# A change to a kernel

A Trainium2 kernel in raw Bass. Each change is traced through the code before it is run; then its result is given, and at the end why.

## The inputs

From the reference program:

~~~python
D_MODEL = 1024
BATCH = 1
SEQ = 256
DEPTH = 2
N_MIXERS = 2
N_CONV_LAYERS = (DEPTH + 1) // 2
N_ATTN_LAYERS = DEPTH // 2
D_FF = 2816
CONV_WIDTH = 31
DIFF_HEAD_DIM = 64
N_DIFF_HEADS = D_MODEL // (2 * DIFF_HEAD_DIM)
Q_BLOCK = 128
EPS = 1e-6
kernel_name = "hybrid_conformer_conv_diff_attn_macaron"
_drawn_inputs = setup_inputs
def setup_inputs(seed: int = 0) -> dict:
    key = jax.random.key(seed)
    ks = jax.random.split(key, 24)
    D, F, W, H, d = D_MODEL, D_FF, CONV_WIDTH, N_DIFF_HEADS, DIFF_HEAD_DIM
    NC, NA = N_CONV_LAYERS, N_ATTN_LAYERS
    nrm = lambda k, shape, s: jax.random.normal(k, shape, jnp.float32) * s
    gain = lambda k, shape: 1.0 + nrm(k, shape, 0.02)
    return {
        "x": nrm(ks[0], (BATCH, SEQ, D), 1.0),
        "ffn_norm": gain(ks[1], (DEPTH, 2, D)),
        "ffn_w_in": nrm(ks[2], (DEPTH, 2, D, 2 * F), D ** -0.5),
        "ffn_w_out": nrm(ks[3], (DEPTH, 2, F, D), F ** -0.5),
        "mix_norm": gain(ks[4], (DEPTH, D)),
        "conv_w_in": nrm(ks[5], (NC, D, 2 * D), D ** -0.5),
        "conv_b_in": nrm(ks[6], (NC, 2 * D), 0.02),
        "conv_dw": nrm(ks[7], (NC, W, D), W ** -0.5),
        "conv_dw_b": nrm(ks[8], (NC, D), 0.02),
        "conv_ln_g": gain(ks[9], (NC, D)),
        "conv_ln_b": nrm(ks[10], (NC, D), 0.02),
        "conv_w_out": nrm(ks[11], (NC, D, D), D ** -0.5),
        "conv_b_out": nrm(ks[12], (NC, D), 0.02),
        "attn_w_qkv": nrm(ks[13], (NA, D, 3 * D), D ** -0.5),
        "attn_q_norm": gain(ks[14], (NA, d)),
        "attn_k_norm": gain(ks[15], (NA, d)),
        "attn_lq1": nrm(ks[16], (NA, d), 0.1),
        "attn_lk1": nrm(ks[17], (NA, d), 0.1),
        "attn_lq2": nrm(ks[18], (NA, d), 0.1),
        "attn_lk2": nrm(ks[19], (NA, d), 0.1),
        "attn_subln_g": gain(ks[20], (NA, 2 * d)),
        "attn_w_out": nrm(ks[21], (NA, D, D), D ** -0.5),
    }
def setup_inputs(seed=0):
    import zlib
    import numpy as np
    out = dict(_drawn_inputs(seed))
    spreads = {}
    factors = {'ffn_norm': 3.373,
     'mix_norm': 2.917,
     'conv_b_in': 3.73,
     'conv_ln_g': 3.484,
     'conv_ln_b': 3.742,
     'attn_q_norm': 7.459,
     'attn_k_norm': 7.827,
     'attn_subln_g': 6.488}
    for name, (base, spread) in spreads.items():
        noise = np.random.default_rng([zlib.crc32(name.encode()), seed]).standard_normal(out[name].shape)
        drawn = base * np.exp(spread * noise) if base else spread * noise
        out[name] = __import__('jax').numpy.asarray(drawn.astype(out[name].dtype))
    for name, factor in factors.items():
        out[name] = (out[name] * factor).astype(out[name].dtype)
    return out
~~~

## The kernel

This version passes the check below. Parts that the changes do not touch are left out, as marked.

~~~python
import math
from contextlib import ExitStack
import numpy as np
import concourse.bass as bass
from concourse import mybir
ALU = mybir.AluOpType
ACT = mybir.ActivationFunctionType
F32 = mybir.dt.float32
F32R = mybir.dt.float32r
AX_X = mybir.AxisListType.X
P = 128
D = 1024
T = 256
TT = T // P
KT = D // P
F = 2816
W = 31
PAD = W - 1
H = 8
DH = 64
EPS = 1e-6
DEPTH = 2
LAMBDA_INIT = 0.8 - 0.6 * math.exp(-0.3 * 1)
FAR = 1e36
CH = 256
FCH = F // CH
BANK = 512
UNIT = 2048
HALF = UNIT // 2
RAW = 3
# ... lines 31 to 36 stand in the diff
UNIT0, CHUNK0, FFN0 = [], [], []
_u = _c = _f = 0
for _kind, _, _, _chunks in STAGES:
    UNIT0.append(_u)
    CHUNK0.append(_c)
    FFN0.append(_f)
    _u += 2 * _chunks + SECOND[_kind]
    _c += _chunks
# ... lines 45 to 51 stand in the diff
def trunk(nc, x, ffn_norm, ffn_w_in, ffn_w_out, mix_norm, conv_w_in, conv_b_in, conv_dw, conv_dw_b,
          conv_ln_g, conv_ln_b, conv_w_out, conv_b_out, attn_w_qkv, attn_q_norm, attn_k_norm,
          attn_lq1, attn_lk1, attn_lq2, attn_lk2, attn_subln_g, attn_w_out, shape_consts, out):
    with ExitStack() as ctx:
        def sb(name, shape, dt=F32):
            return ctx.enter_context(nc.sbuf_tensor(name, shape, dt))
        def sem(name):
            return ctx.enter_context(nc.semaphore(name))
# ... lines 60 to 62 left out
        xs = sb("xs", [P, TT, D])
        xg = sb("xg", [P, TT, D])
        gain = sb("gain", [P, 2, D])
        a_hi = sb("a_hi", [P, KT, T], F32R)
        a_lo = sb("a_lo", [P, KT, T], F32R)
        h_hi = sb("h_hi", [P, 2, 2, T], F32R)
        h_lo = sb("h_lo", [P, 2, 2, T], F32R)
        hs = sb("hs", [P, 2, TT, CH])
        hid, sil = hs[:, 0, :, :], hs[:, 1, :, :]
        junk = sb("junk", [P, 2, BANK], mybir.dt.bfloat16)
        consts = sb("consts", [P, P + 2 * P])
        ident = consts[:, 0:P]
        dist = consts[:, P:3 * P]
        ss = sb("ss", [P, 6, TT, 2])
        rstd = sb("rstd", [P, 6, TT])
        msq = sb("msq", [P, 6, TT])
        exponent = sb("exponent", [P, 8])
        mix = sb("mix", [P, MIX])
        acc = ctx.enter_context(nc.psum_tensor("acc", [P, 4, BANK], F32))
        pg = ctx.enter_context(nc.psum_tensor("pg", [P, 2, BANK], F32))
        pt = ctx.enter_context(nc.psum_tensor("pt", [P, 2, BANK], F32))
# ... lines 84 to 107 stand in the diff
        qT = mix[:, at:at + H * T].rearrange("p (h n) -> p h n", h=H)
        at += H * T
        kT = mix[:, at:at + H * T].rearrange("p (h n) -> p h n", h=H)
# ... lines 111 to 130 left out
        raw_ready = [sem(f"raw_ready{i}") for i in range(RAW)]
        hi_done = sem("hi_done")
        lo_done = sem("lo_done")
# ... lines 134 to 139 stand in the diff
        turned = sem("turned")
        a_hi_done = sem("a_hi_done")
        a_lo_done = sem("a_lo_done")
        ss_done = sem("ss_done")
        mean_done = sem("mean_done")
        power_done = sem("power_done")
# ... lines 146 to 148 left out
        chunk_out = sem("chunk_out")
        hid_turned = sem("hid_turned")
        h_hi_done = sem("h_hi_done")
        h_lo_done = sem("h_lo_done")
# ... lines 153 to 159 stand in the diff
        u_turned = sem("u_turned")
        pad_zero = sem("pad_zero")
# ... lines 162 to 168 stand in the diff
        s_lo_done = sem("s_lo_done")
        at_loaded = sem("at_loaded")
        lam_sum = sem("lam_sum")
# ... lines 172 to 184 left out
        on_done = sem("on_done")
        on_turned = sem("on_turned")
# ... lines 187 to 192 stand in the diff
                return ffn_w_in[layer, which].rearrange("(k p) n -> p k n", p=P), F
            if kind == "conv":
                return conv_w_in[0].rearrange("(k p) n -> p k n", p=P), D
# ... lines 196 to 201 left out
        def _(sp):
# ... lines 203 to 205 left out
            def load_first(s, n, c, part, i=0):
# ... lines 207 to 210 left out
                for g in range(2):
                    if apart is not None:
                        sp.dma_start(dst[:, :, g * CH:(g + 1) * CH],
                                     src[:, rows, bass.ds(c * CH + g * apart, CH)]).then_inc(raw_ready[n % RAW], 16)
# ... lines 215 to 248 left out
            for half in range(2):
                for t in range(TT):
                    sp.wait_ge(x_ready, 4 * 5 + 2 * half + t + 1)
                    sp.dma_start(out[0, t * P:(t + 1) * P, half * BANK:(half + 1) * BANK],
                                 xs[:, t, half * BANK:(half + 1) * BANK]).then_inc(out_stored, 16)
            sp.wait_ge(out_stored, 16 * 4)
# ... lines 255 to 271 stand in the diff
            for n, (kind, a, t) in enumerate(POWERS):
                src, dst = {"turn": lambda: (msq[:, a, :], rstd[:, a, :]), "ln": lambda: (ln_v, ln_r),
                            "qk": lambda: (grp[:, t, :], grr[:, t, :]), "out": lambda: (grp[:, a, :], grr[:, a, :])}[kind]()
                pool.wait_ge(mean_done, n + 1)
                nc.gpsimd.tensor_tensor(dst, src, exponent[:, 0:src.shape[-1]], ALU.pow).then_inc(power_done, 1)
                if kind == "turn" and a < 4:
                    pool.wait_ge(xg_ready, 4 * (a + 1))
                    load_gain(a + 2)
                if kind == "turn" and a == CONV:
# ... lines 281 to 286 stand in the diff
                        for c in range(2):
                            for b, v in enumerate((attn_q_norm, attn_k_norm)):
# ... lines 289 to 291 left out
                    for b, v in enumerate((attn_lq1, attn_lk1, attn_lq2, attn_lk2)):
                        pool.dma_start(lam4[:, b, :], v[0].partition_broadcast(P)).then_inc(at_loaded, 16)
        @block.tensor
        def _(pe):
            def unit_ready(n, i=0):
                pe.wait_ge(lo_done, 2 * (n + 1) + i * 2 * RING)
            def products(dst, stat_hi, stat_lo, moves, first, last, begins, ends=None):
                for j, (m_hi, _) in enumerate(moves):
                    mm = pe.matmul(dst[j], stat_hi, m_hi, start=first, stop=False)
                    if begins and j == 0:
                        mm.then_inc(unit_begun, 1)
# ... lines 303 to 308 left out
            def first_unit(n, part, banks, hooks=(), i=0):
                unit_ready(n, i)
                hi, lo = w_hi[n % RING], w_lo[n % RING]
                for k in range(4):
                    if k < len(hooks) and hooks[k] is not None:
                        hooks[k]()
                    kt = 4 * part + k
                    cols = slice(k * BANK, (k + 1) * BANK)
                    for t in range(TT):
                        tok = slice(t * P, (t + 1) * P)
                        end = kt == KT - 1
                        products([banks[t]], a_hi[:, kt, tok], a_lo[:, kt, tok], [(hi[:, cols], lo[:, cols])],
                                 kt == 0, end, k == 0 and t == 0, chunk_done if end else None)
# ... lines 322 to 342 left out
            def turn(r, half):
                for t in range(TT):
                    pe.wait_ge(xg_ready, 4 * r + 2 * half + t + 1)
                    if half:
                        pe.wait_ge(a_lo_done, 4 * r + t + 1)
                    for k in range(4):
                        mm = pe.transpose(pt[:, t, k * P:(k + 1) * P],
                                          xg[:, t, half * BANK + k * P:half * BANK + (k + 1) * P], ident)
# ... lines 351 to 361 stand in the diff
                        for t in range(TT):
                            mm = pe.transpose(pt[:, 0, (2 * k + t) * P:(2 * k + t + 1) * P],
                                              hid[:, t, k * P:(k + 1) * P], ident)
                    mm.then_inc(hid_turned, 1)
                def hidden_ready(c, i=0):
                    pe.wait_ge(h_lo_done, FCH * f + c + 1 + i * 2)
                def left(slot):
# ... lines 369 to 379 stand in the diff
                    hidden_ready(c - 1, i)
                    second_unit(n + 2, left((c - 1) % 2), first, False, lambda: turn_hidden(c, i), i)
# ... lines 382 to 390 left out
            def conv(s):
                u, c0 = UNIT0[s], CHUNK0[s]
                chunks = STAGES[s][3]
                def turn_u(c):
                    pe.wait_ge(chunk_out, 2 * (c0 + c + 1))
                    if c >= 2:
                        pe.wait_ge(u_placed, c - 1)
                    for k in range(2):
                        for t in range(TT):
                            mm = pe.transpose(pt[:, c % 2, (2 * k + t) * P:(2 * k + t + 1) * P],
                                              hid[:, t, k * P:(k + 1) * P], ident)
                    mm.then_inc(u_turned, 1)
                turn(s, 0)
                a_ready(s, 0)
                for c in range(chunks):
                    banks = [(acc if c % 2 else pg)[:, t, :] for t in range(TT)]
                    if c >= 2:
                        pe.wait_ge(chunk_out, 2 * (c0 + c - 1))
                    mid = (lambda: turn(s, 1)) if c == 0 else (lambda: turn_u(c - 1))
                    first_unit(u + 2 * c, 0, banks, (None, None, mid))
# ... lines 411 to 432 stand in the diff
                    pe.wait_ge(s_lo_done, w + 1)
                    second_unit(u + 2 * chunks + w, a_left(w), w == 0, w == KT // 2 - 1)
            def attn(s):
                u, c0 = UNIT0[s], CHUNK0[s]
                def turn_q(c):
                    for t in range(TT):
# ... lines 439 to 441 left out
                        for k in range(4):
                            mm = pe.transpose(pt[:, t, k * P:(k + 1) * P],
                                              xg[:, 0, t * BANK + k * P:t * BANK + (k + 1) * P], ident)
                        mm.then_inc(q_turned, 1)
# ... lines 446 to 532 left out
        def _(act):
            def round_half(n, half, i=0):
                if half == 0:
                    act.wait_ge(raw_ready[n % RAW], 32 * (n // RAW + 1) + i * (32 * RING // RAW))
                    if n >= RING:
                        act.wait_ge(unit_begun, n - RING + 2 + i * RING)
                cols = slice(half * HALF, (half + 1) * HALF)
                nc.scalar.copy(w_hi[n % RING][:, cols], raw[n % RAW][:, cols]).then_inc(hi_done, 1)
            def tick(n, i=0, mid=None):
                if n + AHEAD < UNITS:
                    round_half(n + AHEAD, 0, i)
                if mid is not None:
                    mid()
                if n + AHEAD < UNITS:
                    round_half(n + AHEAD, 1, i)
            def turn(r, half):
                for t in range(TT):
                    act.wait_ge(turned, 4 * r + 2 * half + t + 1)
                    nc.scalar.copy(a_hi[:, 4 * half:4 * half + 4, t * P:(t + 1) * P],
                                   pt[:, t, :].rearrange("p (k n) -> p k n", k=4)).then_inc(a_hi_done, 1)
                for t in range(TT):
                    if r == 0:
                        act.wait_ge(x_loaded, 32)
                    else:
                        act.wait_ge(x_ready, 4 * (r - 1) + 2 * half + t + 1)
                    if 4 * r + 2 * half + t >= 2:
                        act.wait_ge(ss_done, 4 * r + 2 * half + t - 1)
                    nc.scalar.activation(junk[:, t, :], xs[:, t, half * BANK:(half + 1) * BANK], ACT.Square,
                                         accum_out=ss[:, r, t, half:half + 1]).then_inc(ss_done, 1)
            def ffn(s):
                f, u, c0 = FFN0[s], UNIT0[s], CHUNK0[s]
# ... lines 564 to 577 stand in the diff
                tick(u + 2, 0, lambda: hidden(0))
                def chunk(c, i, skip_first):
# ... lines 580 to 595 left out
            def conv(s):
                u, c0 = UNIT0[s], CHUNK0[s]
# ... lines 598 to 628 stand in the diff
                u, c0 = UNIT0[s], CHUNK0[s]
                def squares(c):
                    for t in range(TT):
                        act.wait_ge(chunk_out, 2 * (c0 + c) + t + 1)
                        nc.scalar.activation(xg[:, 1, t * BANK:(t + 1) * BANK], vv[:, t, 0:BANK],
                                             ACT.Square).then_inc(sq_done, 1)
                def place_q(c):
                    dst, a = (qT, 0) if c % 2 == 0 else (kT, 1)
                    if c == 0:
                        act.wait_ge(at_loaded, 16 * 9)
                    for t in range(TT):
                        act.wait_ge(q_turned, 2 * c + t + 1)
                        nc.scalar.activation(dst[:, 4 * (c // 2):4 * (c // 2) + 4, t * P:(t + 1) * P],
                                             pt[:, t, :].rearrange("p (k n) -> p k n", k=4), ACT.Copy,
                                             scale=gq[:, a:a + 1]).then_inc(q_placed, 1)
# ... lines 644 to 680 left out
                for n in range(H + 1, 2 * H):
                    exps(n)
                    if n == H + 2:
                        act.wait_ge(o_done, H)
                        nc.scalar.activation(xg[:, 1, :], pg[:, :, :].rearrange("p a n -> p (a n)"), ACT.Square).then_inc(osq_done, 1)
# ... lines 686 to 689 left out
                nc.scalar.activation(xg[:, 1, :], pg[:, :, :].rearrange("p a n -> p (a n)"), ACT.Square).then_inc(osq_done, 1)
                tick(u + 12)
                for t in range(TT):
                    for j in range(2):
                        act.wait_ge(on_turned, 2 * t + j + 1)
                        nc.scalar.activation(a_hi[:, 4 * j:4 * j + 4, t * P:(t + 1) * P],
                                             pt[:, j, :].rearrange("p (k n) -> p k n", k=4), ACT.Copy,
# ... lines 697 to 705 stand in the diff
        def _(dve):
            links = [0]
            def link(ins):
                links[0] += 1
                ins.then_inc(step, 1)
                dve.wait_ge(step, links[0])
            def power_ready(*key):
                dve.wait_ge(power_done, POWER_AT[key] + 1)
            def rest_half(n, half, i=0):
                dve.wait_ge(hi_done, 2 * n + half + 1 + i * 2 * RING)
                cols = slice(half * HALF, (half + 1) * HALF)
                nc.vector.tensor_tensor(w_lo[n % RING][:, cols], raw[n % RAW][:, cols],
                                        w_hi[n % RING][:, cols].bitcast(F32), ALU.subtract).then_inc(lo_done, 1)
            def tick(n, i=0, mid=None):
                if n + AHEAD < UNITS:
                    rest_half(n + AHEAD, 0, i)
                if mid is not None:
                    mid()
                if n + AHEAD < UNITS:
                    rest_half(n + AHEAD, 1, i)
            def update(r, half, scale):
                cols = slice(half * BANK, (half + 1) * BANK)
                for t in range(TT):
                    if r:
                        dve.wait_ge(acc_done, 4 * (r - 1) + 2 * half + t + 1)
                        nc.vector.scalar_tensor_tensor(out=xs[:, t, cols], in0=acc[:, 2 * t + half, :], scalar=scale,
                                                       in1=xs[:, t, cols], op0=ALU.mult, op1=ALU.add).then_inc(x_ready, 1)
                    if r < len(STAGES):
                        if r:
# ... lines 735 to 741 stand in the diff
                for t in range(TT):
                    dve.wait_ge(a_hi_done, 4 * r + 2 * half + t + 1)
                    dst = (slice(None), slice(4 * half, 4 * half + 4), slice(t * P, (t + 1) * P))
                    nc.vector.tensor_tensor(a_lo[dst], pt[:, t, :].rearrange("p (k n) -> p k n", k=4),
                                            a_hi[dst].bitcast(F32), ALU.subtract).then_inc(a_lo_done, 1)
            def token_factors(r):
                dve.wait_ge(ss_done, 4 * (r + 1))
                link(nc.vector.tensor_tensor(msq[:, r, :], ss[:, r, :, 0], ss[:, r, :, 1], ALU.add))
# ... lines 750 to 755 stand in the diff
                turn_rest(s, 1)
                token_factors(s)
            def ffn(s):
                f, u, c0 = FFN0[s], UNIT0[s], CHUNK0[s]
# ... lines 760 to 766 stand in the diff
                    dve.wait_ge(h_hi_done, FCH * f + c + 1 + i * 2)
                    nc.vector.tensor_tensor(h_lo[:, c % 2, :, :].rearrange("p k n -> p (k n)"), pt[:, 0, :],
                                            h_hi[:, c % 2, :, :].rearrange("p k n -> p (k n)").bitcast(F32),
                                            ALU.subtract).then_inc(h_lo_done, 1)
# ... lines 771 to 791 left out
            def conv(s):
                u, c0 = UNIT0[s], CHUNK0[s]
                chunks = STAGES[s][3]
                def glu(c):
# ... lines 796 to 854 stand in the diff
                u, c0 = UNIT0[s], CHUNK0[s]
                def lambdas():
                    dve.wait_ge(at_loaded, 16 * 9)
                    for a in range(2):
                        link(nc.vector.tensor_tensor(lprod, lam4[:, 2 * a, :], lam4[:, 2 * a + 1, :], ALU.mult))
                        mm = nc.vector.reduce_sum(lsum[:, a:a + 1], lprod, AX_X)
                        if a == 0:
                            link(mm)
                    mm.then_inc(lam_sum, 1)
                def take(c):
                    src = [(acc[:, 2 + t, :] if c % 2 else pg[:, t, :]) for t in range(TT)]
                    for t in range(TT):
                        dve.wait_ge(chunk_done, 2 * (c0 + c) + t + 1)
                        cols = slice(0, BANK) if c < 4 else slice((c - 4) * BANK, (c - 3) * BANK)
                        nc.vector.tensor_scalar(vv[:, t, cols], src[t], rstd[:, s, t:t + 1], None,
                                                ALU.mult).then_inc(chunk_out, 1)
# ... lines 871 to 951 left out
                for t in range(TT):
                    for j in range(2):
                        dve.wait_ge(o_hi_done, 2 * t + j + 1)
                        dst = (slice(None), slice(4 * j, 4 * j + 4), slice(t * P, (t + 1) * P))
                        nc.vector.scalar_tensor_tensor(out=a_lo[dst], in0=pt[:, j, :].rearrange("p (k n) -> p k n", k=4),
                                                       scalar=gs, in1=a_hi[dst].bitcast(F32), op0=ALU.mult,
# ... lines 958 to 966 stand in the diff
            update(len(STAGES), 0, 0.5)
            update(len(STAGES), 1, 0.5)
# ... lines 969 to 981 left out
    consts = np.concatenate([np.eye(P), np.where(away < 0, FAR, away)], axis=1).astype(np.float32)
# ... lines 983 to 987 left out
~~~

## The check

Each version is built for the chip and then run in the instruction-level simulator with its race detector on. The run must end, and the outputs must be finite and agree with the reference within bounds. A version can fail by a data race, a semaphore race, a deadlock, NaN or inf, wrong values, a read of memory that it has not written, or a refusal by the build. The simulator fills memory that was never written with NaN and refuses most reads of bytes that still belong to an earlier tile.

## Change 1, to the kernel above

~~~diff
--- before.py
+++ after.py
@@ -31,6 +31,11 @@
 RING = 6
 AHEAD = 4
 MIX = 7600
+VK = 4
+PK = KT - VK
+DIAGS = 3
+ROWS = W + 3
+HEAD, STEP, TAIL = 3, DIAGS, 1
 STAGES = [("ffn", 0, 0, FCH), ("conv", 0, 0, 2 * D // BANK), ("ffn", 0, 1, FCH),
           ("ffn", 1, 0, FCH), ("attn", 1, 0, 3 * D // BANK), ("ffn", 1, 1, FCH)]
 SECOND = {"ffn": FCH, "conv": KT // 2, "attn": KT // 2}
@@ -45,7 +50,7 @@
     _f += _kind == "ffn"
 UNITS = _u
 CONV, ATTN = 1, 4
-POWERS = [("turn", 0, 0), ("turn", 1, 0), ("ln", 0, 0), ("ln", 1, 0), ("turn", 2, 0), ("turn", 3, 0), ("turn", 4, 0)] \
+POWERS = [("turn", 0, 0), ("turn", 1, 0), ("ln", 0, 0), ("turn", 2, 0), ("turn", 3, 0), ("turn", 4, 0)] \
     + [("qk", c, t) for c in range(4) for t in range(TT)] + [("out", 0, 0), ("out", 1, 0), ("turn", 5, 0)]
 POWER_AT = {key: n for n, key in enumerate(POWERS)}
 QK_CHUNKS = [0, 2, 1, 3, 4, 5]
@@ -84,24 +89,29 @@
         at = 0
         ab = mix[:, at:at + TT * BANK].rearrange("p (t n) -> p t n", t=TT)
         at += TT * BANK
-        sg = mix[:, at:at + TT * CH].rearrange("p (t n) -> p t n", t=TT)
-        at += TT * CH
-        up = mix[:, at:at + KT * (PAD + T)].rearrange("p (k n) -> p k n", k=KT)
-        at += KT * (PAD + T)
+        sg = sil
+        up = mix[:, at:at + VK * (PAD + T)].rearrange("p (k n) -> p k n", k=VK)
+        at += VK * (PAD + T)
         cv = mix[:, at:at + KT * T].rearrange("p (k n) -> p k n", k=KT)
         at += KT * T
-        taps = mix[:, at:at + KT * W].rearrange("p (k w) -> p k w", k=KT)
-        at += KT * W
-        chan = mix[:, at:at + 3 * KT].rearrange("p (a k) -> p a k", a=3)
-        at += 3 * KT
+        rows = cv[:].rearrange("p k n -> p (k n)")[0:ROWS, 0:D]
+        chan = mix[:, at:at + KT * ROWS].rearrange("p (k w) -> p k w", k=KT)
+        at += KT * ROWS
+        tap_hi = mix[:, at:at + PK * W].rearrange("p (k w) -> p k w", k=PK).bitcast(F32R)
+        at += PK * W
+        tap_lo = mix[:, at:at + PK * W].rearrange("p (k w) -> p k w", k=PK)
+        at += PK * W
         b_out = mix[:, at:at + D]
         at += D
-        bn = mix[:, at:at + 12].rearrange("p (a s) -> p a s", a=2)
-        at += 12
-        mv = mix[:, at:at + 2]
-        at += 2
-        ln_v, ln_r = mix[:, at:at + 1], mix[:, at + 1:at + 2]
-        at += 2
+        bn = mix[:, at:at + 24].rearrange("p (t a s) -> p t a s", t=TT, a=2)
+        at += 24
+        mv = mix[:, at:at + 4].rearrange("p (t a) -> p t a", t=TT)
+        at += 4
+        ln_v, ln_r, ln_b = mix[:, at:at + 2], mix[:, at + 2:at + 4], mix[:, at + 4:at + 5]
+        at += 5
+        in_h = [h[:].rearrange("p a k n -> p (a k n)") for h in (h_hi, h_lo)]
+        diag_hi, diag_lo = (h[:, 0:DIAGS * P].rearrange("p (s n) -> p s n", n=P) for h in in_h)
+        up_hi, up_lo = (h[:, DIAGS * P:DIAGS * P + 2 * (PAD + T)].rearrange("p (k n) -> p k n", k=2) for h in in_h)
         assert at <= MIX
         b_in = xg
         at = 0
@@ -134,6 +144,7 @@
         unit_begun = sem("unit_begun")
         x_loaded = sem("x_loaded")
         consts_loaded = sem("consts_loaded")
+        gain0_loaded = sem("gain0_loaded")
         gain_loaded = [sem("gain_loaded0"), sem("gain_loaded1")]
         x_ready = sem("x_ready")
         xg_ready = sem("xg_ready")
@@ -153,7 +164,16 @@
         acc_done = sem("acc_done")
         out_stored = sem("out_stored")
         step = sem("step")
-        cv_loaded = sem("cv_loaded")
+        rows_loaded = sem("rows_loaded")
+        rows_turned = sem("rows_turned")
+        chan_set = sem("chan_set")
+        tap_lo_set = sem("tap_lo_set")
+        b_out_loaded = sem("b_out_loaded")
+        up_lo_set = sem("up_lo_set")
+        diag_hi_set = sem("diag_hi_set")
+        diag_lo_set = sem("diag_lo_set")
+        diag_used = sem("diag_used")
+        cv_taken = sem("cv_taken")
         bin_loaded = sem("bin_loaded")
         sig_done = sem("sig_done")
         ab_done = sem("ab_done")
@@ -162,7 +182,8 @@
         u_placed = sem("u_placed")
         tap_done = sem("tap_done")
         c_turned = sem("c_turned")
-        ln_done = sem("ln_done")
+        ln_b_set = sem("ln_b_set")
+        ln_done = [sem(f"ln_done{t}") for t in range(TT)]
         n_turned = sem("n_turned")
         act_done = sem("act_done")
         s_hi_done = sem("s_hi_done")
@@ -187,6 +208,19 @@
         o_hi_done = sem("o_hi_done")
         o_lo_done = sem("o_lo_done")
         block = ctx.enter_context(nc.Block())
+        def over_taps(engine, pair, do, after_head=None):
+            def at_tap(j, i):
+                for b in range(2):
+                    do(2 * (pair * W + j) + b, 2 * pair + b, j if type(i) is int else i * STEP + j, i)
+            for j in range(HEAD):
+                at_tap(j, 0)
+            if after_head is not None:
+                after_head()
+            with engine.Fori(0, (W - HEAD - TAIL) // STEP) as i:
+                for j in range(HEAD, HEAD + STEP):
+                    at_tap(j, i)
+            for j in range(W - TAIL, W):
+                at_tap(j, 0)
         def w_in_source(s):
             kind, layer, which, _ = STAGES[s]
             if kind == "ffn":
@@ -255,17 +289,13 @@
         @block.gpsimd
         def _(pool):
             gains = [ffn_norm[0, 0], mix_norm[0], ffn_norm[0, 1], ffn_norm[1, 0], mix_norm[1], ffn_norm[1, 1]]
-            pool.dma_start(consts[:, :], shape_consts).then_inc(consts_loaded, 16)
             def load_gain(n):
                 pool.dma_start(gain[:, n % 2, :], gains[n].partition_broadcast(P)).then_inc(gain_loaded[n % 2], 16)
-            load_gain(0)
             load_gain(1)
-            with nc.allow_non_contiguous_dma(reason="per-channel vectors, once"):
-                for k in range(KT):
-                    pool.dma_start(taps[:, k, :], conv_dw[0, :, k * P:(k + 1) * P].rearrange("w p -> p w")).then_inc(cv_loaded, 16)
-                for a, v in enumerate((conv_dw_b, conv_ln_g, conv_ln_b)):
-                    pool.dma_start(chan[:, a, :], v[0].rearrange("(k p) -> p k", p=P)).then_inc(cv_loaded, 16)
-            pool.dma_start(b_out, conv_b_out[0].partition_broadcast(P)).then_inc(cv_loaded, 16)
+            pool.dma_start(rows[0:W, :], conv_dw[0]).then_inc(rows_loaded, 16)
+            for a, v in enumerate((conv_dw_b, conv_ln_g, conv_ln_b)):
+                pool.dma_start(rows[W + a:W + a + 1, :], v).then_inc(rows_loaded, 16)
+            pool.dma_start(b_out, conv_b_out[0].partition_broadcast(P)).then_inc(b_out_loaded, 16)
             nc.gpsimd.memset(up[:, :, 0:PAD], 0.0).then_inc(pad_zero, 1)
             nc.gpsimd.memset(exponent[:, :], -0.5).then_inc(exponent_set, 1)
             pool.wait_ge(exponent_set, 1)
@@ -281,6 +311,19 @@
                     pool.wait_ge(turned, 4 * (CONV + 1))
                     pool.dma_start(b_in[:].rearrange("p t n -> p (t n)"),
                                    conv_b_in[0].partition_broadcast(P)).then_inc(bin_loaded, 16)
+                    pool.wait_ge(tap_lo_set, 1)
+                    def lower(d, k, tap, i):
+                        if d >= DIAGS:
+                            pool.wait_ge(diag_used, d - DIAGS + 1 + i * 2 * STEP)
+                        nc.gpsimd.tensor_tensor(diag_lo[:, d % DIAGS, :], ident,
+                                                tap_lo[:, k, bass.ds(tap, 1)].to_broadcast([P, P]),
+                                                ALU.mult).then_inc(diag_lo_set, 1)
+                    pool.wait_ge(acc_done, 4 * CONV)
+                    pool.wait_ge(pad_zero, 1)
+                    for padded in (up_hi, up_lo):
+                        nc.gpsimd.tensor_copy(padded[:, :, 0:PAD], up[:, 0:2, 0:PAD]).then_inc(pad_zero, 1)
+                    for pair in range(PK // 2):
+                        over_taps(pool, pair, lower)
                 if kind == "turn" and a == CONV + 1:
                     pool.wait_ge(x_ready, 4 * (CONV + 1))
                     with nc.allow_non_contiguous_dma(reason="per-feature vectors, once"):
@@ -351,11 +394,15 @@
                     mm.then_inc(turned, 1)
             def a_ready(r, half):
                 pe.wait_ge(a_lo_done, 4 * r + 2 * half + 2)
+            def turn_rows():
+                pe.wait_ge(rows_loaded, 16 * 4)
+                for k in range(KT):
+                    mm = pe.transpose(acc[:, 3, k * ROWS:(k + 1) * ROWS], rows[:, k * P:(k + 1) * P], ident[0:ROWS, 0:ROWS])
+                mm.then_inc(rows_turned, 1)
             def ffn(s):
                 f, u, c0 = FFN0[s], UNIT0[s], CHUNK0[s]
                 banks = [pg[:, t, :] for t in range(TT)]
-                def banks_free(c, i=0):
-                    pe.wait_ge(chunk_out, 2 * (c0 + c) + i * 4)
+                banks0 = [acc[:, 2 * t, :] for t in range(TT)]
                 def turn_hidden(c, i=0):
                     pe.wait_ge(chunk_out, 2 * (c0 + c + 1) + i * 4)
                     for k in range(2):
@@ -369,11 +416,12 @@
                     return lambda k: (h_hi[:, slot, k, :], h_lo[:, slot, k, :])
                 turn(s, 0)
                 a_ready(s, 0)
-                first_unit(u, 0, banks, (None, None, lambda: turn(s, 1)))
+                first_unit(u, 0, banks0, (None, None, lambda: turn(s, 1)))
                 a_ready(s, 1)
-                first_unit(u + 1, 1, banks)
+                first_unit(u + 1, 1, banks0, (turn_rows,) if s == 0 else ())
                 def chunk(c, b, i, first):
-                    banks_free(c, i)
+                    if c > 1:
+                        pe.wait_ge(chunk_out, 2 * (c0 + c) + i * 4)
                     n = u + 2 + 3 * (c - 1)
                     first_unit(n, 0, banks, (None, None, lambda: turn_hidden(c - 1, 0)) if first else (), i)
                     first_unit(n + 1, 1, banks, (), i)
@@ -411,22 +459,38 @@
                     if c == 0:
                         a_ready(s, 1)
                     first_unit(u + 2 * c + 1, 1, banks)
-                turn_u(chunks - 1)
-                for t in range(TT):
-                    for k in range(KT):
-                        if t == 0:
-                            pe.wait_ge(tap_done, 2 * W * (k // 2 + 1))
-                        mm = pe.transpose(acc[:, 2 * t + k // 4, (k % 4) * P:(k % 4 + 1) * P],
-                                          cv[:, k, t * P:(t + 1) * P], ident)
-                    mm.then_inc(c_turned, 1)
-                pe.wait_ge(u_placed, chunks)
+                for pair in range(PK // 2):
+                    first = chunks - PK // 2 + pair
+                    if pair:
+                        pe.wait_ge(u_placed, first + 1)
+                    pe.wait_ge(up_lo_set, pair + 1)
+                    pe.wait_ge(pad_zero, 3)
+                    def shifted(d, k, tap, i):
+                        pe.wait_ge(diag_hi_set, d + 1 + i * 2 * STEP)
+                        pe.wait_ge(diag_lo_set, d + 1 + i * 2 * STEP)
+                        dst = acc[:, 2 - 2 * pair + k % 2, 0:T]
+                        d_hi, d_lo = diag_hi[:, d % DIAGS, :], diag_lo[:, d % DIAGS, :]
+                        u_hi, u_lo = up_hi[:, k % 2, bass.ds(tap, T)], up_lo[:, k % 2, bass.ds(tap, T)]
+                        begins, ends = d % (2 * W) < 2, d % (2 * W) >= 2 * W - 2
+                        pe.matmul(dst, d_hi, u_hi, start=begins, stop=False)
+                        pe.matmul(dst, d_hi, u_lo, start=False, stop=False)
+                        pe.matmul(dst, d_lo, u_hi, start=False, stop=ends).then_inc(diag_used, 1)
+                    over_taps(pe, pair, shifted, (lambda: turn_u(chunks - 1)) if pair == 0 else None)
+                for a, k0 in ((1, 4), (0, 0)):
+                    for t, banks in enumerate((pg, pt)):
+                        for k in range(k0, k0 + 4):
+                            if t == 0 and k % 2 == 0:
+                                if k < VK:
+                                    pe.wait_ge(tap_done, W * (k + 2))
+                                else:
+                                    pe.wait_ge(cv_taken, k - VK + 2)
+                            mm = pe.transpose(banks[:, a, (k % 4) * P:(k % 4 + 1) * P], cv[:, k, t * P:(t + 1) * P], ident)
+                        mm.then_inc(c_turned, 1)
                 for j in range(KT // 2):
-                    if j >= 2:
-                        pe.wait_ge(act_done, j - 1)
                     for t in range(TT):
-                        pe.wait_ge(ln_done, t + 1)
+                        pe.wait_ge(ln_done[t], 1)
                         for k in range(2):
-                            mm = pe.transpose(pt[:, j % 2, k * T + t * P:k * T + (t + 1) * P],
+                            mm = pe.transpose((pg if j < 2 else pt)[:, j % 2, k * T + t * P:k * T + (t + 1) * P],
                                               xg[:, t, (2 * j + k) * P:(2 * j + k + 1) * P], ident)
                     mm.then_inc(n_turned, 1)
                 for w in range(KT // 2):
@@ -564,14 +628,31 @@
                 def gate(c, i=0):
                     for t in range(TT):
                         act.wait_ge(chunk_done, 2 * (c0 + c) + t + 1 + i * 4)
-                        nc.scalar.activation(sil[:, t, :], pg[:, t, 0:CH], ACT.Silu,
+                        src = pg[:, t, 0:CH] if c else acc[:, 2 * t, 0:CH]
+                        nc.scalar.activation(sil[:, t, :], src, ACT.Silu,
                                              scale=rstd[:, s, t:t + 1]).then_inc(silu_done, 1)
                 def hidden(c, i=0):
                     act.wait_ge(hid_turned, FCH * f + c + 1 + i * 2)
                     nc.scalar.copy(h_hi[:, c % 2, :, :].rearrange("p k n -> p (k n)"), pt[:, 0, :]).then_inc(h_hi_done, 1)
-                turn(s, 0)
-                tick(u)
-                turn(s, 1)
+                if s == 0:
+                    round_half(0, 0)
+                    round_half(0, 1)
+                    turn(s, 0)
+                    round_half(1, 0)
+                    round_half(1, 1)
+                    turn(s, 1)
+                    for n in range(2, AHEAD):
+                        round_half(n, 0)
+                        round_half(n, 1)
+                    tick(u)
+                    act.wait_ge(rows_turned, 1)
+                    nc.scalar.copy(chan[:].rearrange("p k w -> p (k w)"), acc[:, 3, 0:KT * ROWS]).then_inc(chan_set, 1)
+                    act.wait_ge(chan_set, 1)
+                    nc.scalar.copy(tap_hi, chan[:, VK:KT, 0:W]).then_inc(chan_set, 1)
+                else:
+                    turn(s, 0)
+                    tick(u)
+                    turn(s, 1)
                 tick(u + 1)
                 act.wait_ge(power_done, POWER_AT["turn", s, 0] + 1)
                 gate(0)
@@ -598,31 +679,50 @@
                 chunks = STAGES[s][3]
                 def place(c):
                     act.wait_ge(u_turned, c + 1)
-                    nc.scalar.copy(up[:, 2 * c:2 * c + 2, PAD:PAD + T],
+                    dst = up[:, 2 * c:2 * c + 2, :] if 2 * c < VK else up_hi
+                    if 2 * c > VK:
+                        act.wait_ge(diag_used, W * (2 * c - VK))
+                    nc.scalar.copy(dst[:, :, PAD:PAD + T],
                                    pt[:, c % 2, :].rearrange("p (k n) -> p k n", k=2)).then_inc(u_placed, 1)
+                def upper(d, k, tap, i):
+                    if d >= DIAGS:
+                        act.wait_ge(diag_used, d - DIAGS + 1 + i * 2 * STEP)
+                    nc.scalar.activation(diag_hi[:, d % DIAGS, :], ident, ACT.Copy,
+                                         scale=tap_hi[:, k, bass.ds(tap, 1)].bitcast(F32)).then_inc(diag_hi_set, 1)
+                def take(pair):
+                    act.wait_ge(diag_used, 2 * W * (pair + 1))
+                    for b in range(2):
+                        k = VK + 2 * pair + b
+                        nc.scalar.activation(cv[:, k, :], acc[:, 2 - 2 * pair + b, 0:T], ACT.Identity,
+                                             bias=chan[:, k, W:W + 1]).then_inc(cv_taken, 1)
                 turn(s, 0)
                 tick(u)
                 turn(s, 1)
                 for c in range(chunks):
                     if c:
-                        tick(u + 2 * c)
+                        tick(u + 2 * c, 0, lambda: place(c - 1))
                     tick(u + 2 * c + 1)
                     for t in range(TT):
                         act.wait_ge(ab_done, 2 * c + t + 1)
                         nc.scalar.activation(sg[:, t, :], ab[:, t, CH:2 * CH], ACT.Sigmoid).then_inc(sig_done, 1)
-                    if c:
-                        place(c - 1)
+                over_taps(act, 0, upper)
                 place(chunks - 1)
-                tick(u + 2 * chunks)
+                over_taps(act, 1, upper, lambda: take(0))
+                take(1)
+                act.wait_ge(power_done, POWER_AT["ln", 0, 0] + 1)
+                act.wait_ge(ln_b_set, 1)
+                nc.scalar.activation(xg[:, 1, :], pt[:, :, :].rearrange("p a n -> p (a n)"), ACT.Identity,
+                                     bias=ln_b, scale=ln_r[:, 1:2]).then_inc(ln_done[1], 1)
                 for j in range(KT // 2):
                     act.wait_ge(n_turned, j + 1)
                     for k in range(2):
                         kt = 2 * j + k
-                        mm = nc.scalar.activation(cv[:, kt, :], pt[:, j % 2, k * T:(k + 1) * T], ACT.Silu,
-                                                  bias=chan[:, 2, kt:kt + 1], scale=chan[:, 1, kt:kt + 1])
+                        mm = nc.scalar.activation(cv[:, kt, :], (pg if j < 2 else pt)[:, j % 2, k * T:(k + 1) * T], ACT.Silu,
+                                                  bias=chan[:, kt, W + 2:W + 3], scale=chan[:, kt, W + 1:W + 2])
                     mm.then_inc(act_done, 1)
                     act.wait_ge(act_done, j + 1)
                     nc.scalar.copy(a_hi[:, 2 * j:2 * j + 2, :], cv[:, 2 * j:2 * j + 2, :]).then_inc(s_hi_done, 1)
+                tick(u + 2 * chunks)
                 for w in range(1, 4):
                     tick(u + 2 * chunks + w)
             def attn(s):
@@ -697,9 +797,8 @@
                                              scale=gs).then_inc(o_hi_done, 1)
                 for w in range(1, 4):
                     tick(u + 12 + w)
-            for n in range(AHEAD):
-                round_half(n, 0)
-                round_half(n, 1)
+            act.dma_start(gain[:, 0, :], ffn_norm[0, 0].partition_broadcast(P)).then_inc(gain0_loaded, 16)
+            act.dma_start(consts[:, :], shape_consts).then_inc(consts_loaded, 16)
             for s, (kind, _, _, _) in enumerate(STAGES):
                 {"ffn": ffn, "conv": conv, "attn": attn}[kind](s)
         @block.vector
@@ -735,7 +834,10 @@
                             dve.wait_ge(x_ready, 4 * (r - 1) + 2 * half + t + 1)
                         else:
                             dve.wait_ge(x_loaded, 32)
-                        dve.wait_ge(gain_loaded[r % 2], 16 * (r // 2 + 1))
+                        if r:
+                            dve.wait_ge(gain_loaded[r % 2], 16 * ((r + 1) // 2))
+                        else:
+                            dve.wait_ge(gain0_loaded, 16)
                         nc.vector.tensor_tensor(xg[:, t, cols], xs[:, t, cols], gain[:, r % 2, cols],
                                                 ALU.mult).then_inc(xg_ready, 1)
             def turn_rest(r, half):
@@ -750,6 +852,22 @@
                 nc.vector.tensor_scalar(msq[:, r, :], msq[:, r, :], 1.0 / D, EPS, ALU.mult, ALU.add).then_inc(mean_done, 1)
             def enter(s, scale):
                 update(s, 0, scale)
+                if s == 0:
+                    update(s, 1, scale)
+                    rest_half(0, 0)
+                    rest_half(0, 1)
+                    turn_rest(s, 0)
+                    rest_half(1, 0)
+                    rest_half(1, 1)
+                    turn_rest(s, 1)
+                    token_factors(s)
+                    for n in range(2, AHEAD):
+                        rest_half(n, 0)
+                        rest_half(n, 1)
+                    tick(UNIT0[s])
+                    dve.wait_ge(chan_set, 2)
+                    nc.vector.tensor_tensor(tap_lo, chan[:, VK:KT, 0:W], tap_hi.bitcast(F32), ALU.subtract).then_inc(tap_lo_set, 1)
+                    return
                 turn_rest(s, 0)
                 tick(UNIT0[s])
                 update(s, 1, scale)
@@ -760,7 +878,8 @@
                 def gated(c, i=0):
                     for t in range(TT):
                         dve.wait_ge(silu_done, 2 * (FCH * f + c) + t + 1 + i * 4)
-                        nc.vector.scalar_tensor_tensor(out=hid[:, t, :], in0=pg[:, t, CH:2 * CH],
+                        src = pg[:, t, CH:2 * CH] if c else acc[:, 2 * t, CH:2 * CH]
+                        nc.vector.scalar_tensor_tensor(out=hid[:, t, :], in0=src,
                                                        scalar=rstd[:, s, t:t + 1], in1=sil[:, t, :],
                                                        op0=ALU.mult, op1=ALU.mult).then_inc(chunk_out, 1)
                 def hidden(c, i=0):
@@ -796,59 +915,77 @@
                     src = acc if c % 2 else pg
                     for t in range(TT):
                         dve.wait_ge(chunk_done, 2 * (c0 + c) + t + 1)
-                        for g in range(2):
-                            mm = nc.vector.scalar_tensor_tensor(
-                                out=ab[:, t, g * CH:(g + 1) * CH], in0=src[:, t, g * CH:(g + 1) * CH],
-                                scalar=rstd[:, s, t:t + 1],
-                                in1=b_in[:].rearrange("p t n -> p (t n)")[:, g * D + c * CH:g * D + (c + 1) * CH],
-                                op0=ALU.mult, op1=ALU.add)
-                        mm.then_inc(ab_done, 1)
+                        nc.vector.scalar_tensor_tensor(
+                            out=ab[:, t, :].rearrange("p (g n) -> p g n", g=2),
+                            in0=src[:, t, :].rearrange("p (g n) -> p g n", g=2),
+                            scalar=rstd[:, s, t:t + 1], in1=b_in[:, :, c * CH:(c + 1) * CH],
+                            op0=ALU.mult, op1=ALU.add).then_inc(ab_done, 1)
                     for t in range(TT):
                         dve.wait_ge(sig_done, 2 * c + t + 1)
                         nc.vector.tensor_tensor(hid[:, t, :], ab[:, t, 0:CH], sg[:, t, :], ALU.mult).then_inc(chunk_out, 1)
-                def convolve(c):
+                def first_tap(c):
                     dve.wait_ge(u_placed, c + 1)
                     for k in (2 * c, 2 * c + 1):
-                        nc.vector.tensor_scalar(cv[:, k, :], up[:, k, 0:T], taps[:, k, 0:1], chan[:, 0, k:k + 1],
+                        nc.vector.tensor_scalar(cv[:, k, :], up[:, k, 0:T], chan[:, k, 0:1], chan[:, k, W:W + 1],
                                                 ALU.mult, ALU.add).then_inc(tap_done, 1)
-                    base = 2 * W * c
-                    with dve.Fori(0, PAD // 2) as i:
-                        for j in (1, 2):
+                def more_taps(c, start, stop):
+                    with dve.Fori(0, (stop - start) // 2) as i:
+                        for j in (start, start + 1):
                             for b, k in enumerate((2 * c, 2 * c + 1)):
-                                dve.wait_ge(tap_done, base + 2 * (j - 1) + b + 1 + i * 4)
+                                dve.wait_ge(tap_done, 2 * (W * c + j - 1) + b + 1 + i * 4)
                                 nc.vector.scalar_tensor_tensor(
                                     out=cv[:, k, :], in0=up[:, k, bass.ds(i * 2 + j, T)],
-                                    scalar=taps[:, k, bass.ds(i * 2 + j, 1)], in1=cv[:, k, :],
+                                    scalar=chan[:, k, bass.ds(i * 2 + j, 1)], in1=cv[:, k, :],
                                     op0=ALU.mult, op1=ALU.add).then_inc(tap_done, 1)
-                    dve.wait_ge(tap_done, base + 2 * W)
-                dve.wait_ge(cv_loaded, 16 * (KT + 4))
+                def lower_input(c):
+                    dve.wait_ge(u_placed, c + 1)
+                    nc.vector.tensor_tensor(up_lo[:, :, PAD:PAD + T], pt[:, c % 2, :].rearrange("p (k n) -> p k n", k=2),
+                                            up_hi[:, :, PAD:PAD + T].bitcast(F32), ALU.subtract).then_inc(up_lo_set, 1)
                 dve.wait_ge(bin_loaded, 16)
                 dve.wait_ge(pad_zero, 1)
                 power_ready("turn", s, 0)
-                for c in range(chunks):
-                    if c:
-                        tick(u + 2 * c)
-                    tick(u + 2 * c + 1)
-                    glu(c)
-                    if c:
-                        convolve(c - 1)
-                tick(u + 2 * chunks)
-                convolve(chunks - 1)
-                for t in range(TT):
-                    nc.vector.tensor_tensor(xs[:, t, :], xs[:, t, :], b_out, ALU.add)
-                for t in range(TT):
-                    dve.wait_ge(c_turned, t + 1)
-                    for a in range(2):
-                        link(nc.vector.bn_stats(bn[:, a, :], acc[:, 2 * t + a, :]))
-                    link(nc.vector.bn_aggr(mv, bn))
-                    nc.vector.tensor_scalar(ln_v, mv[:, 1:2], EPS, None, ALU.add).then_inc(mean_done, 1)
-                    power_ready("ln", t, 0)
-                    nc.vector.tensor_scalar(xg[:, t, :], acc[:, 2 * t:2 * t + 2, :].rearrange("p a n -> p (a n)"),
-                                            mv[:, 0:1], ln_r, ALU.subtract, ALU.mult).then_inc(ln_done, 1)
+                tick(u + 1)
+                glu(0)
+                tick(u + 2)
+                tick(u + 3)
+                glu(1)
+                first_tap(0)
+                more_taps(0, 1, 5)
+                tick(u + 4)
+                tick(u + 5)
+                glu(2)
+                more_taps(0, 5, 9)
+                tick(u + 6)
+                lower_input(2)
+                tick(u + 7)
+                glu(3)
+                more_taps(0, 9, W)
+                first_tap(1)
+                more_taps(1, 1, 3)
+                lower_input(3)
+                more_taps(1, 3, W)
+                for a in (1, 0):
+                    for t, banks in enumerate((pg, pt)):
+                        dve.wait_ge(c_turned, (2 - 2 * a) + t + 1)
+                        mm = nc.vector.bn_stats(bn[:, t, a, :], banks[:, a, :])
+                        if a == 0:
+                            link(mm)
+                            link(nc.vector.bn_aggr(mv[:, t, :], bn[:, t, :, :]))
+                nc.vector.tensor_scalar(ln_v, mv[:, :, 1], EPS, None, ALU.add).then_inc(mean_done, 1)
+                power_ready("ln", 0, 0)
+                nc.vector.scalar_tensor_tensor(out=ln_b, in0=mv[:, 1, 0:1], scalar=-1.0, in1=ln_r[:, 1:2],
+                                               op0=ALU.mult, op1=ALU.mult).then_inc(ln_b_set, 1)
+                nc.vector.tensor_scalar(xg[:, 0, :], pg[:, :, :].rearrange("p a n -> p (a n)"),
+                                        mv[:, 0, 0:1], ln_r[:, 0:1], ALU.subtract, ALU.mult).then_inc(ln_done[0], 1)
                 for j in range(KT // 2):
                     dve.wait_ge(s_hi_done, j + 1)
                     nc.vector.tensor_tensor(a_lo[:, 2 * j:2 * j + 2, :], cv[:, 2 * j:2 * j + 2, :],
                                             a_hi[:, 2 * j:2 * j + 2, :].bitcast(F32), ALU.subtract).then_inc(s_lo_done, 1)
+                dve.wait_ge(b_out_loaded, 16)
+                tick(u + 2 * chunks)
+                for t in range(TT):
+                    mm = nc.vector.tensor_tensor(xs[:, t, :], xs[:, t, :], b_out, ALU.add)
+                link(mm)
                 for w in range(1, 4):
                     tick(u + 2 * chunks + w)
             def attn(s):
@@ -958,9 +1095,6 @@
                                                        op1=ALU.subtract).then_inc(o_lo_done, 1)
                 for w in range(1, 4):
                     tick(u + 12 + w)
-            for n in range(AHEAD):
-                rest_half(n, 0)
-                rest_half(n, 1)
             for s, (kind, _, _, _) in enumerate(STAGES):
                 enter(s, 0.5 if s and STAGES[s - 1][0] == "ffn" else 1.0)
                 {"ffn": ffn, "conv": conv, "attn": attn}[kind](s)
~~~

### Trace

1. Hunks in order.
   - Constants: VK=4, PK=4, DIAGS=3, ROWS=34, HEAD/STEP/TAIL=3/3/1. POWERS has one "ln" entry.
   - `mix` is laid out again; `rows` lies over `cv`, `sg` over `sil`, and diagonals plus `up_hi`/`up_lo` over `h_hi`/`h_lo`.
   - New semaphores; `ln_done` becomes a list. `over_taps` is new.
   - Pool: consts and gain 0 leave its queue; row loads, pad copies and `lower` come in.
   - PE: `turn_rows` into acc bank 3, ffn chunk 0 into acc banks 0 and 2, four conv channel blocks as matmuls, LN transposes through pg and pt.
   - ACT: stage 0 start order, chan/tap_hi, `place`, `upper`, `take`, LN for t=1, a later tick.
   - DVE: gain waits, stage 0 order, tap_lo, merged `ab`, split taps, `lower_input`, LN, `b_out` add.

2. Space. `mix`: 1024+1144+2048+272+124+124+1024+24+4+5 = 5793, under 7600. `h_hi` holds 2*2*256 = 1024 elements per partition; 3*128 + 2*286 = 956. `turn_rows` writes 8*34 = 272 fp32 of one 512-fp32 bank.

3. Gains. `16 * ((r + 1) // 2)` gives r=1:16, 2:16, 3:32, 4:32, 5:48. Slot 1 gets loads 1,3,5 and slot 0 gets 2,4 on `gain_loaded`; gain 0 has its own semaphore. The counts fit. Load 2 overwrites slot 0 after `xg_ready` 4, which follows the reads of gain 0.

4. Could the stage 0 order deadlock? ACT: round 0, turn half 0, round 1, turn half 1, rounds 2, 3, 4. DVE follows in the same order, with both updates first. PE unit 0 needs lo_done 2, and its hook `turn(s, 1)` needs a_lo_done from `turn_rest(s, 0)`, which comes earlier. Unit 1 needs lo_done 4, issued before `turn_rest(s, 1)`. `turn_rows` needs only four Pool DMAs, 64. ACT waits rows_turned after round 4, which PE reaches without it. No cycle.

5. chan and taps. Rows 0..30 are taps, 31 the bias, 32 the LN gain, 33 the LN bias; the reads at W, W+1, W+2 agree. The copy waits rows_turned, tap_hi waits chan_set 1, tap_lo waits 2. ACT itself never waits chan_set 2 before `upper`, but DVE waits it and ACT later waits on DVE counts. `rows` aliases cv; the first cv write is on DVE after chan_set 2, which follows rows_turned.

6. Chunk 0 in acc banks 0 and 2. Does `update` still read them? `update(s, 0)` reads `acc[:, 2 * t + half, :]`, banks 0 and 2, before incrementing xg_ready, for which `turn(s, 0)` waits. `update(s, 1)` reads banks 1 and 3, so there is no collision. Before the second unit starts those banks, `hidden_ready(0)` waits h_lo_done, which follows gate and gated. Bank 3 of `turn_rows` was read before chan_set 2, earlier on DVE than gated. ACT and DVE read one bank in turn through silu_done.

7. Removed `banks_free`. For c=1 pg was last used by the previous stage and is finished before its acc_done. The calls of `chunk` are in omitted lines; `first` implies a peeled c=1, and the wait stays for c>1.

8. Tap loop. (31-3-1)//3 = 9 trips. Head taps 0..2; trip 0 has 3..5, trip 4 has 15..17, trip 8 has 27..29; tail 30. Each trip covers 6 values of d, a multiple of 3, so the slot d%3 is static. In trip i the wait is d-2+6i: at j=3, b=0, i=0, d=6, wait 4, meaning d=3, the previous user of slot 0, is done. Tail d=60 waits 58. Pair 1 starts at d=62, slot 2, wait 60; d=59 held slot 2. Correct on ACT and Pool. PE waits d+1+6i on both diagonals. `begins` is true for d=0,1,62,63, one per bank; each group owns its bank, so the zero region of the Trainium skill's PSUM page clears nobody else's bits.

9. Banks of the taps. Pair 0 uses acc 2,3; chunks 1 and 3 use acc 0,1. Pair 1 uses 0,1 after `turn_u(3)`, which waits chunk_out of glu(3). `take(0)` reads 2,3 while pair 1 writes 0,1. `take(1)` waits diag_used 124.

10. up_hi/up_lo reuse. `place(3)` waits diag_used W*2 = 62, all pair 0 matmuls; `lower_input(3)` waits u_placed 4, so up_lo is also free. PE pair 1 waits u_placed 4 and up_lo_set 2. Pads: Pool waits acc_done 4 and pad_zero 1, and PE waits 3. Both DVE and ACT read pt bank c%2, but u_placed orders them, so no read-read collision. Off-diagonal products are zero times finite values.

11. Deadlock in conv? PE pair 0 needs up_lo_set 1: DVE reaches `lower_input(2)` after glu(2), and place(2) needs turn_u(2), the hook of unit u+6, which needs glu(2) and u_placed 1. glu(3) needs sigmoids that ACT issues before `over_taps(act, 0)`. PE head uses d=0..5, then turn_u(3) needs glu(3): available. Pool gets tap_lo_set and acc_done 4 early. ACT place(3) waits 62, produced with ACT and Pool diagonals already done. ACT pair 1 head needs PE pair 1, hence `lower_input(3)`; DVE reaches it after its own taps and u_placed 4. `tick(u+6)` needs unit_begun u+6, met by chunk 2. The delayed `tick(u+8)` rounds u+12, while units to u+11 were rounded by tick(u+7). No cycle.

12. DVE tap counts. `more_taps(0,1,5)`: waits 1.. and ends with count 10; (5,9) starts at wait 9, ends at 18; (9,31) has 11 trips and ends at 62. Block 1 adds 62 with (1,3) and (3,31), 1+14 trips. PE's `W * (k + 2)` is 62 at k=0 and 124 at k=2. cv_taken waits are 2 and 4.

13. LN. c_turned goes 1,2 for a=1 and 3,4 for a=0; DVE waits 1,2,3,4. The a=1 statistics are unlinked, but the linked a=0 op comes after them on the same engine and is waited for. Banks pg[:,1]/pt[:,1] are read while PE writes [:,0]: different banks. A single pow covers [P,2]; mean_done rises once, matching POWERS. ln_b = -mean*rstd suits `scale*x+bias`. PE writes pg only after ln_done[0]; pt at j=2 comes after ln_done[1]. The missing act_done wait closes because j=0..3 use four distinct banks. `xg` was b_in, whose last read in glu(3) came before.

14. Operands. Pool touches only SBUF. The outputs of the tap matmuls are 256 fp32 columns in one bank. DVE takes one PSUM input in `lower_input` (pt) and in `ab`. The merged `b_in[:, :, c*CH:...]` indexes g*D + c*CH as before. `b_out` is waited on, and the adds are linked before update(2); the attention loads over `mix` wait x_ready 8, after them.

15. Weighing. No fault was found. The riskiest new access is the rewriting of up_hi/up_lo and of the three diagonal slots while PE reads them; `act.wait_ge(diag_used, W * (2 * c - VK))` and the d-DIAGS+1 waits close it. Remaining doubt lies in omitted ffn loop lines and builder handling of dynamic F32R slices. The forecast is a pass.

Verdict before the run: it passes the check (chance of passing: 88 in 100).

### Result

The version passed the check.

## Why change 1 passed

A near version failed with a data race:

~~~text
RaceCondition: Single-core race (core 0)
READ(xs) without proper synchronization with prior op WRITE(xs) which is DVE instruction #306, but this READ is only synchronized with DVE instructions through #305.
Prior Instruction I-5968 : DVE TensorTensor out=[dt.float32@xs_set:[[2048, 128], [1, 1024]]] in=[dt.float32@xs_set:[[2048, 128], [1, 1024]], dt.float32@mix_set+4736:[[7600, 128], [1, 1024]]] op=AluOpType.add 
[cut]
~~~

From that version to this one:

~~~diff
--- before.py
+++ after.py
@@ -985,5 +985,6 @@
                 tick(u + 2 * chunks)
                 for t in range(TT):
-                    nc.vector.tensor_tensor(xs[:, t, :], xs[:, t, :], b_out, ALU.add)
+                    mm = nc.vector.tensor_tensor(xs[:, t, :], xs[:, t, :], b_out, ALU.add)
+                link(mm)
                 for w in range(1, 4):
                     tick(u + 2 * chunks + w)
~~~

The move of the `b_out` addition is the easiest place to break. Before the change, `xs[:, t, :] += b_out` ran before the LN statistics. The `link(...)` calls on `bn_stats` and `bn_aggr` that followed made DVE wait on later DVE instructions, and so also covered the additions.

Now the additions stand after `tick(u + 2 * chunks)`. Only more `tick` calls follow before the next stage's `update`, which reads `in1=xs[:, t, cols]`. Those ticks wait on `hi_done` and `update` waits on `acc_done`; neither count follows from the additions. The lines `mm = nc.vector.tensor_tensor(...)` and `link(mm)` close this: the last addition raises `step` and DVE waits for it, and that also covers the t=0 addition issued before it.

The near version lacked exactly these lines. Its message names a READ of `xs` against DVE instruction #306, synchronised only through #305. I-5968 is an `add` with input `mix_set+4736`. The regions laid out before `b_out` add up to 1024+1144+2048+272+124+124 = 4736, so it is the `b_out` addition, and its `xs` offset of zero makes it t=0. The reader is cut off; it is likely the next `update`. The message shows that a read needs a wait or an explicit drain that covers the earlier write. That this holds on one engine too is stated by the Trainium skill's VectorE page: the DRAIN does not make a same-engine read after a write safe.

The trace in hindsight. The forecast was right. Step 14 holds the deciding line: "the adds are linked before update(2)". It is brief, and does not say that the old position was covered by the LN links. Step 15 ranked the reuse of `up_hi`/`up_lo` and the diagonal slots above it, and the `diag_used` waits do close that reuse. Steps 7 and 15 touch omitted ffn loop lines, and step 15 left open the dynamic F32R slices. The pass settles for the build and the simulator that neither broke; behaviour on a chip was not run.

To carry over. When an in-place update on VectorE is moved past the last linked instruction of its stage, check that a later wait on the same engine still covers it before the next read of that tensor.
